# Layer-0 attention front end: hand-ordered weight split, projection and fill schedule driven by letter strings, with K head duplication moved to DMA

A Trainium2 kernel in Tile, reviewed for correctness before it was run.

## The reference

~~~python
import math
import jax, jax.numpy as jnp
from jax import lax
import numpy as np
D_MODEL = 1024
BATCH = 1
SEQ = 256
DEPTH = 2
GRID_W = 64
Q_BLOCK = 128
HEAD_DIM = 64
ROPE_THETA = 10000.0
EPS = 1e-6
NEG_INF = -1e30
A_HEADS = 8
A_KV_HEADS = 2
B_HEADS = 8
B_BRANCHES = ((128, 1), (512, 4), (2048, 16))
NUM_BUCKETS = 32
REL_MAX_DISTANCE = 1024
C_HEADS = 16
C_Q_RANK = 256
C_KV_RANK = 128
C_NOPE_DIM = 64
C_ROPE_DIM = 32
C_V_DIM = 64
D_FF = 4 * D_MODEL
A_Q_W = A_HEADS * HEAD_DIM
A_KV_W = A_KV_HEADS * HEAD_DIM
B_W = B_HEADS * HEAD_DIM
AB_IN_W = A_Q_W + 2 * A_KV_W + 3 * B_W
AB_OUT_IN = A_Q_W + B_W
C_DOWN_W = C_Q_RANK + C_KV_RANK + C_ROPE_DIM
C_QK_DIM = C_NOPE_DIM + C_ROPE_DIM
C_OUT_IN = C_HEADS * C_V_DIM
N_EVEN = (DEPTH + 1) // 2
N_ODD = DEPTH // 2
kernel_name = "hybrid_gqa_dilated_mla_encoder"
def rms_norm(x, g):
    xf = x.astype(jnp.float32)
    y = xf * lax.rsqrt(jnp.mean(xf * xf, axis=-1, keepdims=True) + EPS)
    return (y * g.astype(jnp.float32)).astype(x.dtype)
def rope_angles(pos, dim):
    inv_freq = ROPE_THETA ** (-jnp.arange(0, dim, 2, dtype=jnp.float32) / dim)
    return pos.astype(jnp.float32)[:, None] * inv_freq[None, :]
def apply_rope(x, cos, sin):
    xf = x.astype(jnp.float32)
    half = x.shape[-1] // 2
    x1, x2 = xf[..., :half], xf[..., half:]
    out = jnp.concatenate([x1 * cos - x2 * sin, x2 * cos + x1 * sin], axis=-1)
    return out.astype(x.dtype)
def unblock(o):
    nb, b, q = o.shape[:3]
    return jnp.moveaxis(o, 0, 1).reshape((b, nb * q) + o.shape[3:])
def t5_bucket(rel):
    nb = NUM_BUCKETS // 2
    max_exact = nb // 2
    base = jnp.where(rel > 0, nb, 0)
    n = jnp.abs(rel)
    nf = jnp.maximum(n, 1).astype(jnp.float32)
    large = max_exact + (jnp.log(nf / max_exact) / math.log(REL_MAX_DISTANCE / max_exact)
                         * (nb - max_exact)).astype(jnp.int32)
    large = jnp.minimum(large, nb - 1)
    return base + jnp.where(n < max_exact, n, large)
def gqa_attention(q, k, v):
    b, s = q.shape[:2]
    rep = A_HEADS // A_KV_HEADS
    q = q.reshape(b, s, A_KV_HEADS, rep, HEAD_DIM)
    scale = HEAD_DIM ** -0.5
    def block(i):
        qb = lax.dynamic_slice_in_dim(q, i * Q_BLOCK, Q_BLOCK, axis=1)
        logits = jnp.einsum('bqgrd,bkgd->bgrqk', qb, k).astype(jnp.float32) * scale
        p = jax.nn.softmax(logits, axis=-1).astype(v.dtype)
        return jnp.einsum('bgrqk,bkgd->bqgrd', p, v)
    o = unblock(lax.map(block, jnp.arange(s // Q_BLOCK)))
    return o.reshape(b, s, A_HEADS * HEAD_DIM)
def dilated_attention(q, k, v, rel_bias):
    b, s = q.shape[:2]
    scale = HEAD_DIM ** -0.5
    pad = max((w // (2 * d)) * d for w, d in B_BRANCHES)
    kp = jnp.pad(k, ((0, 0), (pad, pad), (0, 0), (0, 0)))
    vp = jnp.pad(v, ((0, 0), (pad, pad), (0, 0), (0, 0)))
    offsets, biases = [], []
    for w, d in B_BRANCHES:
        n_side = w // (2 * d)
        off = jnp.arange(-n_side, n_side + 1, dtype=jnp.int32) * d
        offsets.append(off)
        biases.append(rel_bias[t5_bucket(off)].astype(jnp.float32).T)
    def block(i):
        t = i * Q_BLOCK + jnp.arange(Q_BLOCK, dtype=jnp.int32)
        qb = lax.dynamic_slice_in_dim(q, i * Q_BLOCK, Q_BLOCK, axis=1)
        outs, lses = [], []
        for off, bias in zip(offsets, biases):
            pos = t[:, None] + off[None, :]
            valid = (pos >= 0) & (pos < s)
            kg = jnp.take(kp, pos + pad, axis=1)
            vg = jnp.take(vp, pos + pad, axis=1)
            logits = jnp.einsum('bqhd,bqkhd->bhqk', qb, kg).astype(jnp.float32) * scale
            logits = jnp.where(valid[None, None], logits + bias[None, :, None, :], NEG_INF)
            m = jnp.max(logits, axis=-1, keepdims=True)
            p = jnp.exp(logits - m)
            l = jnp.sum(p, axis=-1, keepdims=True)
            o = jnp.einsum('bhqk,bqkhd->bqhd', (p / l).astype(vg.dtype), vg)
            outs.append(o.astype(jnp.float32))
            lses.append((m + jnp.log(l))[..., 0])
        wts = jax.nn.softmax(jnp.stack(lses, axis=0), axis=0)
        wts = jnp.transpose(wts, (0, 1, 3, 2))[..., None]
        return jnp.sum(jnp.stack(outs, axis=0) * wts, axis=0).astype(q.dtype)
    o = unblock(lax.map(block, jnp.arange(s // Q_BLOCK)))
    return o.reshape(b, s, B_HEADS * HEAD_DIM)
def mla_attention(xn, w_down, q_norm_g, kv_norm_g, w_uq, w_ukv, cos, sin):
    b, s = xn.shape[:2]
    h = xn @ w_down
    c_q, c_kv, k_r = jnp.split(h, [C_Q_RANK, C_Q_RANK + C_KV_RANK], axis=-1)
    q = (rms_norm(c_q, q_norm_g) @ w_uq).reshape(b, s, C_HEADS, C_QK_DIM)
    q_n, q_r = q[..., :C_NOPE_DIM], q[..., C_NOPE_DIM:]
    q_r = apply_rope(q_r, cos[:, None, :], sin[:, None, :])
    k_r = apply_rope(k_r, cos, sin)
    kv = (rms_norm(c_kv, kv_norm_g) @ w_ukv).reshape(b, s, C_HEADS, C_NOPE_DIM + C_V_DIM)
    k_n, v = kv[..., :C_NOPE_DIM], kv[..., C_NOPE_DIM:]
    scale = C_QK_DIM ** -0.5
    def block(i):
        qnb = lax.dynamic_slice_in_dim(q_n, i * Q_BLOCK, Q_BLOCK, axis=1)
        qrb = lax.dynamic_slice_in_dim(q_r, i * Q_BLOCK, Q_BLOCK, axis=1)
        logits = (jnp.einsum('bqhd,bkhd->bhqk', qnb, k_n)
                  + jnp.einsum('bqhr,bkr->bhqk', qrb, k_r)).astype(jnp.float32) * scale
        p = jax.nn.softmax(logits, axis=-1).astype(v.dtype)
        return jnp.einsum('bhqk,bkhd->bqhd', p, v)
    o = unblock(lax.map(block, jnp.arange(s // Q_BLOCK)))
    return o.reshape(b, s, C_OUT_IN)
def setup_inputs(seed: int = 0) -> dict:
    key = jax.random.key(seed)
    ks = jax.random.split(key, 20)
    f32 = jnp.float32
    def w(k, shape, fan_in):
        return jax.random.normal(k, shape, f32) * (fan_in ** -0.5)
    def g(k, shape):
        return 1.0 + 0.02 * jax.random.normal(k, shape, f32)
    return {
        "x": jax.random.normal(ks[0], (BATCH, SEQ, D_MODEL), f32),
        "norm_mix_g": g(ks[1], (DEPTH, D_MODEL)),
        "norm_mlp_g": g(ks[2], (DEPTH, D_MODEL)),
        "ab_w_in": w(ks[3], (N_EVEN, D_MODEL, AB_IN_W), D_MODEL),
        "a_q_norm_g": g(ks[4], (N_EVEN, HEAD_DIM)),
        "a_k_norm_g": g(ks[5], (N_EVEN, HEAD_DIM)),
        "ab_w_out": w(ks[6], (N_EVEN, AB_OUT_IN, D_MODEL), AB_OUT_IN),
        "rel_bias": 0.2 * jax.random.normal(ks[7], (NUM_BUCKETS, B_HEADS), f32),
        "c_w_down": w(ks[8], (N_ODD, D_MODEL, C_DOWN_W), D_MODEL),
        "c_q_norm_g": g(ks[9], (N_ODD, C_Q_RANK)),
        "c_kv_norm_g": g(ks[10], (N_ODD, C_KV_RANK)),
        "c_w_uq": w(ks[11], (N_ODD, C_Q_RANK, C_HEADS * C_QK_DIM), C_Q_RANK),
        "c_w_ukv": w(ks[12], (N_ODD, C_KV_RANK, C_HEADS * (C_NOPE_DIM + C_V_DIM)), C_KV_RANK),
        "c_w_out": w(ks[13], (N_ODD, C_OUT_IN, D_MODEL), C_OUT_IN),
        "mlp_w1": w(ks[14], (DEPTH, D_MODEL, D_FF), D_MODEL),
        "mlp_w2": w(ks[15], (DEPTH, D_FF, D_MODEL), D_FF),
        "final_norm_g": g(ks[16], (D_MODEL,)),
    }
def reference(x, norm_mix_g, norm_mlp_g, ab_w_in, a_q_norm_g, a_k_norm_g, ab_w_out,
              rel_bias, c_w_down, c_q_norm_g, c_kv_norm_g, c_w_uq, c_w_ukv, c_w_out,
              mlp_w1, mlp_w2, final_norm_g):
    b, s, _ = x.shape
    rows = s // GRID_W
    row = jnp.repeat(jnp.arange(rows, dtype=jnp.int32), GRID_W)
    col = jnp.tile(jnp.arange(GRID_W, dtype=jnp.int32), rows)
    ang_ax = jnp.concatenate([rope_angles(row, HEAD_DIM // 2),
                              rope_angles(col, HEAD_DIM // 2)], axis=-1)
    cos_ax, sin_ax = jnp.cos(ang_ax)[:, None, :], jnp.sin(ang_ax)[:, None, :]
    ang_c = rope_angles(jnp.arange(s, dtype=jnp.int32), C_ROPE_DIM)
    cos_c, sin_c = jnp.cos(ang_c), jnp.sin(ang_c)
    split_ab = np.cumsum([A_Q_W, A_KV_W, A_KV_W, B_W, B_W]).tolist()
    h = x
    for layer in range(DEPTH):
        j = layer // 2
        hn = rms_norm(h, norm_mix_g[layer])
        if layer % 2 == 0:
            proj = hn @ ab_w_in[j]
            qa, ka, va, qb, kb, vb = jnp.split(proj, split_ab, axis=-1)
            qa = rms_norm(qa.reshape(b, s, A_HEADS, HEAD_DIM), a_q_norm_g[j])
            ka = rms_norm(ka.reshape(b, s, A_KV_HEADS, HEAD_DIM), a_k_norm_g[j])
            qa = apply_rope(qa, cos_ax, sin_ax)
            ka = apply_rope(ka, cos_ax, sin_ax)
            va = va.reshape(b, s, A_KV_HEADS, HEAD_DIM)
            o_a = gqa_attention(qa, ka, va)
            o_b = dilated_attention(qb.reshape(b, s, B_HEADS, HEAD_DIM),
                                    kb.reshape(b, s, B_HEADS, HEAD_DIM),
                                    vb.reshape(b, s, B_HEADS, HEAD_DIM), rel_bias)
            mix = jnp.concatenate([o_a, o_b], axis=-1) @ ab_w_out[j]
        else:
            o_c = mla_attention(hn, c_w_down[j], c_q_norm_g[j], c_kv_norm_g[j],
                                c_w_uq[j], c_w_ukv[j], cos_c, sin_c)
            mix = o_c @ c_w_out[j]
        h = h + mix
        hn = rms_norm(h, norm_mlp_g[layer])
        h = h + jnp.square(jax.nn.relu(hn @ mlp_w1[layer])) @ mlp_w2[layer]
    return rms_norm(h, final_norm_g)
_drawn_inputs = setup_inputs
def setup_inputs(seed=0):
    import zlib
    import numpy as np
    out = dict(_drawn_inputs(seed))
    spreads = {}
    factors = {'norm_mix_g': 7.994,
     'a_q_norm_g': 8.0,
     'a_k_norm_g': 8.0,
     'c_q_norm_g': 8.0,
     'c_kv_norm_g': 8.0,
     'final_norm_g': 2.841}
    for name, (base, spread) in spreads.items():
        noise = np.random.default_rng([zlib.crc32(name.encode()), seed]).standard_normal(out[name].shape)
        drawn = base * np.exp(spread * noise) if base else spread * noise
        out[name] = __import__('jax').numpy.asarray(drawn.astype(out[name].dtype))
    for name, factor in factors.items():
        out[name] = (out[name] * factor).astype(out[name].dtype)
    return out
~~~

## The kernel before

This version passed the check below.

Parts that the change does not touch are left out, as marked.

~~~python
import math
from contextlib import ExitStack
from itertools import chain
import numpy as np
import concourse.bass as bass
import concourse.tile as tile
from concourse import mybir
from concourse._compat import with_exitstack
F32 = mybir.dt.float32
F32R = mybir.dt.float32r
BF16 = mybir.dt.bfloat16
AF = mybir.ActivationFunctionType
OP = mybir.AluOpType
AX = mybir.AxisListType
PSUM = bass.MemoryType.PSUM
DRAM = bass.MemoryType.DRAM
P = 128
D = 1024
S = 256
NT = S // P
KT = D // P
GRID_W = 64
EPS = 1e-6
NEG = -1e30
HA = 8
HB = 8
HC = 16
DFF = 4096
CW = 2048
BRANCHES = ((128, 1), (512, 4), (2048, 16))
NUM_BUCKETS = 32
REL_MAX_DISTANCE = 1024
G_MIX, G_MLP, G_CQ, G_CKV = 0, 16, 32, 34
N_G = 36
R_AQ, R_AK, R_FIN = 0, 64, 128
N_R = 128 + D
K_COSA, K_SINA, K_CS, K_KR, K_ID, K_FLIP = 0, 128, 256, 512, 768, 896
N_K = 1024
def shape_constants():
# ... lines 40 to 43 left out
    col = np.tile(np.arange(GRID_W, dtype=f), S // GRID_W)
# ... lines 45 to 77 left out
    oh[NUM_BUCKETS, len(d):] = NEG
    return c, oh
def weight_chunks():
    order = [("qA", 0), ("qA", 1), ("kvA", 0)]
    order += [("qkB", i) for i in range(4)] + [("vB", 0), ("vB", 1)]
    order += [("outA", i) for i in range(4)]
    for l in range(2):
        if l == 1:
            order += [("down", 0), ("down", 1), ("uq", 0), ("uq", 1), ("ukv", 0)]
            order += [("outC", i) for i in range(4)]
        for u in range(17):
            if u < 16:
                order.append((f"w1_{l}", u))
            if u > 0:
                order.append((f"w2_{l}", u - 1))
    return order
RAW_BUFS, W_BUFS, LEAD = 3, 8, 4
N_SPIN = 12
FILL_AB = (("ba", "sb", "ba"),
           ("b", "a"), ("ba", "b"), ("b", "a"), ("ba", "v"), ("bv", ""), ("bv", "v"), ("bv", ""), ("bv", "v"),
           ("bv", ""), ("bv", ""), ("o", ""), ("o", ""), ("o", ""), ("o", ""), ("o", ""), ("o", "oo"))
SHARE_C = (1, 1, 2, 1, 1, 2) + (1,) * 10
SIDE_STEPS = (1, 1, 2, 1, 1, 1, 1, 1, 1)
ORDER = weight_chunks()
N_CH = len(ORDER)
def pack_weights(ab_w_in, ab_w_out, c_w_down, c_w_uq, c_w_ukv, c_w_out, mlp_w1, mlp_w2):
    win, wout = ab_w_in[0], ab_w_out[0]
    def kmajor(w):
        r, c = w.shape
        return w.reshape(r // P, P, c).transpose(1, 0, 2).reshape(P, -1)
    perm = np.concatenate([np.arange(64) + 64 * h for j in range(4) for h in (j, j + 4)])
    qa = win[:, :512][:, perm]
    kva, qb, kb, vb = win[:, 512:768], win[:, 768:1280], win[:, 1280:1792], win[:, 1792:2304]
    wout = np.concatenate([wout[:512][perm], wout[512:]], 0)
    kr = c_w_down[0][:, 384:]
    krs = np.concatenate([kr[:, 16:], kr[:, :16]], 1)
    down = np.concatenate([c_w_down[0][:, :384], krs, krs, kr, kr], 1)
    uq = c_w_uq[0].reshape(256, HC, 96)
    uq = np.concatenate([uq, uq[:, :, 80:96], uq[:, :, 64:80]], 2).reshape(256, HC * 128)
    ukv = c_w_ukv[0].reshape(128, HC, 2, 64).transpose(0, 2, 1, 3).reshape(128, 2048)
    out = np.zeros((N_CH, P, CW), np.float32)
    for i, (name, j) in enumerate(ORDER):
        if name == "qA":
            a = kmajor(qa[512 * j:512 * j + 512])
        elif name == "kvA":
            a = kmajor(kva)
        elif name == "qkB":
            half, which = divmod(j, 2)
            a = kmajor((qb, kb)[which][:, 256 * half:256 * half + 256])
        elif name == "vB":
            a = kmajor(vb[512 * j:512 * j + 512])
        elif name in ("outA", "outC"):
            w = wout if name == "outA" else c_w_out[0]
            kh, c = divmod(j, 2)
            a = kmajor(w[512 * kh:512 * kh + 512, 512 * c:512 * c + 512])
        elif name == "down":
            a = kmajor(down[512 * j:512 * j + 512])
        elif name == "uq":
            a = kmajor(uq[:, 1024 * j:1024 * j + 1024])
        elif name == "ukv":
            a = ukv
        elif name.startswith("w1"):
            a = kmajor(mlp_w1[int(name[3])][:, 256 * j:256 * j + 256])
        else:
            a = kmajor(mlp_w2[int(name[3])][256 * j:256 * j + 256])
        out[i] = a
    return out
@with_exitstack
def encoder(ctx: ExitStack, tc: tile.TileContext, x, xg, wall, grow, const, onehot, relb, out):
    nc = tc.nc
    cp = ctx.enter_context(tc.tile_pool(name="cp", bufs=1))
    wp = ctx.enter_context(tc.tile_pool(name="wp", bufs=1))
    ap = ctx.enter_context(tc.tile_pool(name="ap", bufs=1))
    sp = ctx.enter_context(tc.tile_pool(name="sp", bufs=4))
    ps = ctx.enter_context(tc.tile_pool(name="ps", bufs=1, space=PSUM))
    dp = ctx.enter_context(tc.tile_pool(name="dp", bufs=1, space=DRAM))
    def psum(tag, bufs):
        return ps.tile([P, 512], F32, name=tag, tag=tag, bufs=bufs)
    def mm_bank():
        return psum("mm", 4)
    def s_bank():
        return psum("s", 2)
    def t_bank():
        return psum("o", 2)
    def o_bank():
        return psum("o", 2)
    def small(n, bufs=4):
        return sp.tile([P, n], F32, name=f"sm{n}", tag=f"sm{n}", bufs=bufs)
    def work():
        return sp.tile([P, 512], F32, name="work", tag="work", bufs=5)
    def halves(z):
        return z.rearrange("p (m t) -> p m t", m=2)
    raws, parts, done = {}, {}, set()
    at = {"take": 0, "piece": 0, "quarter": 0}
    def load(i, pieces=1):
        if i >= N_CH:
            return
        raws[i] = wp.tile([P, CW], F32, name="raw", tag="raw", bufs=RAW_BUFS)
        for q in range(pieces):
            s = slice(q * CW // pieces, (q + 1) * CW // pieces)
            nc.sync.dma_start(raws[i][:, s], wall[i, :, s])
    def split_piece(cast=nc.scalar.copy):
        i, q = divmod(at["piece"], 4)
        n = 2 if i >= 5 else 1
        at["piece"] += n
        if q % 2 == 0:
            parts[i, q // 2] = [wp.tile([P, CW // 2], F32R, name=z, tag=z, bufs=W_BUFS) for z in ("whi", "wlo")]
        hi, lo = parts[i, q // 2]
        raw = raws[i][:, 512 * q:512 * (q + n)]
        s = slice(512 * (q % 2), 512 * (q % 2 + n))
        cast = cast(hi[:, s], raw)
        nc.vector.tensor_tensor(lo[:, s], raw, hi[:, s].bitcast(F32), op=OP.subtract)
        if q + n == 4:
            load(i + RAW_BUFS)
        return cast
    def pump(n=2):
        for _ in range(n):
            p = at["piece"]
            if p >= 4 * N_CH or p >= at["quarter"] + LEAD:
                return
            if p % 4 == 0 and p // 4 >= 4 and p // 4 - 4 not in done:
                return
            split_piece()
    def quarter(n=2):
        at["quarter"] += 1
        pump(n)
    def take(name, j, n, whole=True):
        i = at["take"]
        assert ORDER[i] == (name, j), (ORDER[i], name, j)
        at["take"] += 1
        while whole and at["piece"] < 4 * i + 4:
            split_piece()
        def operand(k, c=slice(None)):
            half, kk = divmod(k, n // 2)
            return tuple(z.rearrange("p (k c) -> p k c", k=n // 2)[:, kk, c] for z in parts[i, half])
        return i, operand
    ALL = slice(None)
    def cols(i, n=P):
        return slice(i * n, i * n + n)
    def mm3(out, a, b, first, last):
        (ah, al), (bh, bl) = a, b
        nc.tensor.matmul(out, ah, bh, start=first, stop=False)
        nc.tensor.matmul(out, ah, bl, start=False, stop=False)
        return nc.tensor.matmul(out, al, bh, start=False, stop=last)
    def pair(z, *idx):
        return z[0][idx], z[1][idx]
    def tok(z, k, t):
        return pair(z, ALL, k, cols(t))
    g = cp.tile([P, N_G], F32, name="g")
    xgt = ap.tile([P, N_G + KT * S], F32, name="xgt", tag="OT0")
    def xT(k):
        return xgt[:, N_G + k * S:N_G + k * S + S]
    def load_x(eng, a, b):
        lo, hi = (N_G + k * S if k else 0 for k in (a, b))
        eng.dma_start(xgt[:, lo:hi], xg[:, lo:hi])
    def hold(dma, ins):
        tc.add_manual_dep(dma.ins, ins.ins.name, mybir.DependencyInfo(
# ... lines 235 to 243 left out
    kc = cp.tile([P, N_K], F32, name="kc")
    xh = cp.tile([P, NT, D], F32, name="xh")
    for i in range(2):
        raws[i] = wp.tile([P, CW], F32, name="raw", tag="raw", bufs=RAW_BUFS)
    for q in range(4):
        nc.sync.dma_start(raws[0][:, cols(q, 512)], wall[0, :, cols(q, 512)])
    for q in range(2):
        load_x(nc.sync, 4 + 2 * q, 6 + 2 * q)
        nc.sync.dma_start(raws[1][:, cols(q, 1024)], wall[1, :, cols(q, 1024)])
    ident, flip = kc[:, K_ID:K_ID + P], kc[:, K_FLIP:K_FLIP + P]
    junk = cp.tile([P, 512], BF16, name="junk")
    mhalf = cp.tile([P, 18], F32, name="mhalf")
    nc.gpsimd.memset(mhalf, -0.5)
    ones = cp.tile([P, P], F32, name="ones")
    nc.gpsimd.memset(ones, 1.0)
    hTs = ap.tile([P, KT, 2, S], F32R, name="hTs", tag="hTs")
    hT = [hTs[:, :, i] for i in range(2)]
    def rsqrt(u, n, dst):
        y, z = (small(18)[:, :n] for _ in range(2))
        if len(u.shape) == 3:
            y, z, dst = (v.rearrange("p (t h) -> p t h", t=u.shape[1]) for v in (y, z, dst))
            m = mhalf[:, :n].rearrange("p (t h) -> p t h", t=u.shape[1])
        else:
            m = mhalf[:, :n]
        nc.gpsimd.tensor_tensor(y, u, m, op=OP.pow)
# ... lines 269 to 271 left out
        nc.gpsimd.tensor_tensor(dst, y, z, op=OP.mult)
    def squares(part, t, c):
        nc.scalar.activation(junk, xh[:, t, cols(c, 512)], AF.Square, accum_out=part[:, 2 * c + t:2 * c + t + 1])
    def mean_of(part, u):
        nc.gpsimd.tensor_tensor(u, part[:, 0:2], part[:, 2:4], op=OP.add)
        nc.gpsimd.tensor_scalar(u, u, 1.0 / D, EPS, op0=OP.mult, op1=OP.add)
    def mean_square(name):
        part, u = small(4), cp.tile([P, NT], F32, name=f"u{name}")
# ... lines 280 to 284 left out
    def row_scales(bank, which, columns):
        for t in range(NT):
            dg = sp.tile([P, P], F32, name="dg", tag="dg", bufs=4)
            nc.vector.tensor_scalar(dg, ident, columns(t), None, op0=OP.mult)
            nc.tensor.matmul(bank[:, which * S + t * P:which * S + t * P + P], ones, dg, start=True, stop=True)
    def attention(heads, fill, dst):
# ... lines 291 to 296 left out
        def maxima(h):
            if h < n:
                prob[h] = sp.tile([P, NT, S], F32, name="prob", tag="prob", bufs=3)
# ... lines 300 to 328 left out
        for h in range(n):
# ... lines 330 to 336 left out
            pts[h] = sp.tile([P, 512], F32, name="pts", tag="pts", bufs=3)
# ... lines 338 to 354 left out
    def attention_in_order(heads, fill, dst):
# ... lines 356 to 361 left out
        def maxima(h):
            if h < n:
                prob[h] = sp.tile([P, NT, S], F32, name="prob", tag="prob", bufs=3)
# ... lines 365 to 375 left out
        def turned(h):
# ... lines 377 to 383 left out
            pts[h] = sp.tile([P, 512], F32, name="pts", tag="pts", bufs=3)
# ... lines 385 to 414 left out
        keep(n // 2 - 1, values(n // 2 - 1))
    def scaled_softmax(scale, nscale):
        nb = {}
        def mx(h, sb, p):
            m, nb[h] = small(2), small(2)
            nc.vector.reduce_max(m, halves(sb), axis=AX.X)
            nc.vector.tensor_tensor(nb[h], m, nscale, op=OP.mult)
        def ex(h, sb, p, l):
            for i in range(NT):
                nc.scalar.activation(p[:, i], sb[:, cols(i, S)], AF.Exp, bias=nb[h][:, i:i + 1],
                                     scale=scale[:, i:i + 1], accum_out=l[:, i:i + 1])
        return {"max": mx, "exp": ex, "flip": False}
    def residual(acc, t, c, scale=None):
        dst = xh[:, t, cols(c, 512)]
        with tc.high_priority():
# ... lines 430 to 454 left out
    later = Later()
    def out_first(name, src, acc):
        for c in range(2):
            i, w = take(name, c, 4)
# ... lines 459 to 484 left out
    def mlp(l, final, store):
        h2, down_w = {}, {}
        acc = {}
        with tc.tile_pool(name=f"mlp{l}", bufs=3) as mp:
            if final:
                grw = mp.tile([P, D], F32, name="grw", bufs=1)
                nc.gpsimd.dma_start(grw, bass.AP(tensor=grow.tensor, offset=grow.offset + R_FIN,
                                                 ap=[[0, P], [1, D]]))
            def activate(u, m, bank):
                if m == 0:
                    h2[u] = [mp.tile([P, 2, S], F32R, name=z, tag=z) for z in ("h2h", "h2l")]
# ... lines 496 to 537 left out
            rs2 = cp.tile([P, NT], F32, name=f"rs2{l}")
# ... lines 539 to 566 left out
            for t in range(NT):
                y = mp.tile([P, D], F32, name="y", tag="y", bufs=2)
                sq = small(4)
                def add(acc_part, lo, hi, t=t):
                    dst = xh[:, t, lo:hi]
                    nc.vector.scalar_tensor_tensor(dst, acc_part, rs2[:, t:t + 1], dst, op0=OP.mult, op1=OP.add)
                def square(q, lo, hi, t=t, sq=sq):
                    nc.scalar.activation(junk[:, :hi - lo], xh[:, t, lo:hi], AF.Square, accum_out=sq[:, q:q + 1])
                def gain(eng, lo, hi, t=t, y=y):
                    eng.tensor_tensor(y[:, lo:hi], xh[:, t, lo:hi], grw[:, lo:hi], op=OP.mult)
                down(14, 0, t)
# ... lines 578 to 606 left out
    with tc.tile_pool(name="l0", bufs=1) as lp:
        qA = [lp.tile([P, 4, S], F32R, name=f"qA{s}") for s in range(2)]
        kdA = lp.tile([P, 2, S], F32R, name="kdA")
        klA = lp.tile([P, 2, S], F32R, name="klA")
        vA = lp.tile([P, NT, P], F32, name="vA")
        qB = [lp.tile([P, 4, S], F32R, name=f"qB{s}") for s in range(2)]
        kdB = lp.tile([P, HB, S], F32R, name="kdB")
        klB = lp.tile([P, HB, S], F32R, name="klB")
        vB = lp.tile([P, NT, 512], F32, name="vB")
        early = ap.tile([P, 5 * P], F32, name="early", tag="OT1")
        tab = early[:, :4 * P].rearrange("p (a t e) -> p a t e", a=4, t=NT)
        gaq = early[:, 4 * P:]
        rs_b = lp.tile([P, S], F32, name="rs_b")
        fq = lp.tile([P, HA, NT], F32, name="fq")
        nfq = lp.tile([P, HA, NT], F32, name="nfq")
        rq0 = lp.tile([P, NT], F32, name="rq0")
        rb = lp.tile([NUM_BUCKETS + 1, HB], F32, name="rb")
        OT = [ap.tile([P, KT, S], F32R, name=f"OT{i}", tag=f"OT{i}") for i in range(2)]
        oh = sp.tile([P, 512], F32, name="oh", tag="prob", bufs=3)
# ... lines 626 to 634 left out
        def load_bias(j):
            bias[j] = lp.tile([P, 2, 3 * P], F32, name="bias", tag="bias", bufs=2)
            nc.sync.dma_start(bias[j], bass.AP(tensor=line_d.tensor, offset=line_d.offset + 4 * S * j,
                                               ap=[[1, P], [2 * S, 2], [1, 3 * P]]))
        def rope_a(a, src, heads, i, t):
            b = work()
            v = src.rearrange("p (h e) -> p h e", e=64)
            av, bv = (z[:, :64 * heads].rearrange("p (h e) -> p h e", e=64) for z in (a, b))
            cs, sn = tab[:, i, t], tab[:, i + 1, t]
            nc.vector.tensor_tensor(av, v, cs[:, None, :].to_broadcast([P, heads, 64]), op=OP.mult)
            nc.vector.tensor_tensor(bv[:, :, 0:32], v[:, :, 32:64],
                                    sn[:, None, 0:32].to_broadcast([P, heads, 32]), op=OP.mult)
            nc.vector.tensor_tensor(bv[:, :, 32:64], v[:, :, 0:32],
                                    sn[:, None, 32:64].to_broadcast([P, heads, 32]), op=OP.mult)
            nc.vector.tensor_tensor(a, a, b[:, :64 * heads], op=OP.add)
        def stack(dst, src, col):
            sides = [(s, cols(s, 64), cols(1 - s, 64)) for s in range(2)]
            for s, own, _ in sides:
                nc.scalar.copy(dst[s][own, col[0], col[1]], src[own])
            for s, own, other in sides:
                nc.vector.tensor_tensor(dst[s][other, col[0], col[1]], src[own],
                                        dst[s][own, col[0], col[1]].bitcast(F32), op=OP.subtract)
        sums = sp.tile([P, NT, 10], F32, name="sums", tag="sums", bufs=1)
        st = sp.tile([P, NT, 9], F32, name="st", tag="st", bufs=1)
        fa = lp.tile([P, NT, 9], F32, name="fa")
        kr = sp.tile([P, NT, P], F32, name="kr", tag="pts", bufs=3)
        part, rk = small(4), small(4)
        ua = cp.tile([P, NT], F32, name="ua")
        eu = small(2)
        qr = {}
        def rs0(t):
            return fa[:, t, 8:9]
        def tables():
# ... lines 668 to 678 left out
        def sums_k():
            sk = work()
            for t in range(NT):
                nc.scalar.activation(sk[:, cols(t)], acckv[t][:, :P], AF.Square)
            for t in range(NT):
                nc.vector.reduce_sum(sums[:, t, 8:10], sk[:, cols(t)].rearrange("p (h e) -> p h e", e=64), axis=AX.X)
        def norms():
            mean_of(part, ua)
            nc.gpsimd.tensor_scalar(eu, ua, EPS, None, op0=OP.mult)
            for t in range(NT):
                nc.gpsimd.tensor_scalar(sums[:, t], sums[:, t], 1.0 / 64, eu[:, t:t + 1], op0=OP.mult, op1=OP.add)
            rsqrt(sums[:, :, 8:10], 4, rk)
            nc.gpsimd.tensor_copy(st[:, :, 0:8], sums[:, :, 0:8])
            nc.gpsimd.tensor_copy(st[:, :, 8], ua)
            nc.gpsimd.tensor_tensor(fa, st, mhalf.rearrange("p (t h) -> p t h", t=NT), op=OP.pow)
        def norms_end():
            z = small(18).rearrange("p (t h) -> p t h", t=NT)
            nc.vector.scalar_tensor_tensor(st, st, -0.5, fa, op0=OP.mult, op1=OP.mult)
            nc.vector.tensor_tensor(z, st, fa, op=OP.mult)
            nc.vector.scalar_tensor_tensor(fa, z, 1.5, fa, op0=OP.add, op1=OP.mult)
        def scales():
            f = fa.rearrange("p t h -> p h t")[:, 0:8]
            nc.scalar.activation(rq0, fa[:, :, 8], AF.Copy, scale=0.125)
            nc.scalar.activation(fq, f, AF.Copy, scale=0.125)
            nc.scalar.activation(nfq, f, AF.Copy, scale=-0.125)
        def rope_q(t):
            qr[t] = sp.tile([P, 512], F32, name="qr", tag="prob", bufs=3)
            rope_a(qr[t], acc[t], HA, 0, t)
        def turn_q(t):
            pt = t_bank()
            for j in range(4):
                nc.tensor.transpose(pt[:, cols(j)], qr[t][:, cols(j)], ident)
            stack(qA, pt.rearrange("p (j q) -> p j q", j=4), (ALL, cols(t)))
        def scale_k():
            for t in range(NT):
                for gq in range(2):
                    nc.vector.tensor_scalar(kr[:, t, cols(gq, 64)], kr[:, t, cols(gq, 64)],
                                            rk[:, 2 * t + gq:2 * t + gq + 1], None, op0=OP.mult)
        def turn_k():
            pk = o_bank()
            for t in range(NT):
                nc.tensor.transpose(pk[:, cols(t)], kr[:, t], ident)
            for s in range(2):
                own, other = cols(s, 64), cols(1 - s, 64)
                nc.scalar.copy(kdA[own, s], pk[own, :S])
            for s in range(2):
                own, other = cols(s, 64), cols(1 - s, 64)
                nc.scalar.copy(kdA[other, s], kdA[own, s].bitcast(F32))
            for s in range(2):
                own = cols(s, 64)
                nc.vector.tensor_tensor(klA[own, s], pk[own, :S], kdA[own, s].bitcast(F32), op=OP.subtract)
        def values_a():
            for t in range(NT):
                nc.scalar.activation(vA[:, t], acckv[t][:, P:2 * P], AF.Copy, scale=rs0(t))
        def spread():
            rsp = o_bank()
            row_scales(rsp, 0, rs0)
            nc.scalar.copy(rs_b, rsp[:, :S])
        def qk_b(half):
            i, w = take("qkB", 2 * half, 8)
            pb = mm_bank()
            q = work()
            for t in range(NT):
                for z in range(2):
                    for k in range(4 * z, 4 * z + 4):
                        mm3(pb[:, cols(t, S)], tok(hT, k, t), w(k), k == 0, k == 7)
                    if t + z == 2:
                        done.add(i)
                    quarter()
                    yield
            i, w = take("qkB", 2 * half + 1, 8)
            kb = mm_bank()
            for m in range(2):
                for z in range(2):
                    for k in range(4 * z, 4 * z + 4):
                        mm3(kb[:, cols(m, S)], w(k, cols(m)), pair(hT, ALL, k), k == 0, k == 7)
                    if m + z == 2:
                        done.add(i)
                    quarter()
                    yield
            for t in range(NT):
                nc.scalar.activation(q[:, cols(t, S)], pb[:, cols(t, S)], AF.Copy, scale=rq0[:, t:t + 1])
            yield
            pt = mm_bank()
            for m in range(2):
                for t in range(NT):
                    nc.tensor.transpose(pt[:, m * S + t * P:m * S + t * P + P],
                                        q[:, t * S + m * P:t * S + m * P + P], flip)
            kf = work()
            nc.vector.tensor_tensor(halves(kf), halves(kb), rs_b[:, None, :].to_broadcast([P, 2, S]), op=OP.mult)
            yield
            two = slice(2 * half, 2 * half + 2)
            stack(qB, halves(pt), (two, ALL))
            yield
            sides = [(cols(s, 64), cols(1 - s, 64), slice(4 * half + s, 4 * half + s + 3, 2)) for s in range(2)]
            for own, other, hs in sides:
                nc.scalar.copy(kdB[own, hs], halves(kf[own]))
            yield
            for own, other, hs in sides:
                nc.vector.tensor_tensor(klB[own, hs], halves(kf[own]), kdB[own, hs].bitcast(F32), op=OP.subtract)
            yield
            for own, other, hs in sides:
                nc.scalar.copy(kdB[other, hs], halves(kf[own]))
            yield
        def v_b():
            va = [mm_bank() for _ in range(NT)]
            for j in range(2):
                i, w = take("vB", j, 4)
                for k in range(4):
                    for t in range(NT):
                        mm3(va[t], tok(hT, 4 * j + k, t), w(k), j + k == 0, j * 4 + k == 7)
                    if k == 3:
                        done.add(i)
                    quarter()
                    yield
            for t in range(NT):
                nc.scalar.activation(vB[:, t], va[t], AF.Copy, scale=rs0(t))
            yield
        def scores_two(q, kd, kl, s, j, order):
            def f(sb):
                for i in range(NT):
                    o = sb[:, cols(i, S)]
                    nc.tensor.matmul(o, q[s][:, j, cols(order[i])], kd, start=True, stop=False)
                    nc.tensor.matmul(o, q[s][:, j, cols(order[i])], kl, start=False, stop=True)
            return f
        def head_a(h):
            j, s = divmod(h, 2)
            return {"scores": scores_two(qA, kdA[:, s], klA[:, s], s, j, (0, 1)),
                    "v": lambda c: vA[:, c, cols(s, 64)],
                    **scaled_softmax(fq[:, 2 * j + s], nfq[:, 2 * j + s])}
        def head_b(h):
            j, s = divmod(h, 2)
            nb = {}
            def mx(n, sb, p):
                m, nb[0] = small(2), small(2)
                for i in range(NT):
                    nc.vector.tensor_tensor_reduce(
                        out=p[:, i], in0=sb[:, cols(i, S)], in1=bias[j][:, s, i * P:i * P + S],
                        op0=OP.add, op1=OP.max, scale=1.0, scalar=-3.0e38, accum_out=m[:, i:i + 1])
                nc.vector.tensor_scalar(nb[0], m, -1.0, None, op0=OP.mult)
                if s == 1 and j < 2:
                    load_bias(j + 2)
            def ex(n, sb, p, l):
                for i in range(NT):
                    nc.scalar.activation(p[:, i], p[:, i], AF.Exp, bias=nb[0][:, i:i + 1],
                                         accum_out=l[:, i:i + 1])
            return {"scores": scores_two(qB, kdB[:, h], klB[:, h], s, j, (1, 0)), "max": mx, "exp": ex,
                    "v": lambda c: vB[:, c, cols(h, 64)], "flip": True}
        b0 = qk_b(0)
        acc = [mm_bank() for _ in range(NT)]
        acckv = [mm_bank() for _ in range(NT)]
        with tc.manual_schedule():
            spin = s_bank()
            for _ in range(N_SPIN):
                nc.tensor.matmul(spin, idle[:, :P], idle, start=True, stop=True)
            nc.gpsimd.tensor_copy(g, xgt[:, :N_G])
            for j in range(2):
                i, w = take("qA", j, 4, whole=False)
                for k in range(4):
                    kk = 4 * j + k
                    gc = xgt[:, G_MIX + kk:G_MIX + kk + 1]
                    cast = split_piece(nc.scalar.copy if kk else nc.vector.tensor_copy)
                    if kk == 2:
                        raws[2] = wp.tile([P, CW], F32, name="raw", tag="raw", bufs=RAW_BUFS)
                        hold(nc.sync.dma_start(raws[2], wall[2]), cast)
                        nc.sync.dma_start(kc, const)
                    if kk == 4:
                        nc.sync.dma_start(xh, x.rearrange("(t p) d -> p t d", p=P))
                    nc.scalar.activation(hT[0][:, kk], xT(kk), AF.Copy, scale=gc)
                    nc.vector.scalar_tensor_tensor(hT[1][:, kk], xT(kk), gc, hT[0][:, kk].bitcast(F32),
                                                   op0=OP.mult, op1=OP.subtract)
                    for t in range(NT):
                        mm3(acc[t], tok(hT, kk, t), w(k), kk == 0, kk == 7)
                    at["quarter"] += 1
                done.add(i)
            tables()
            i, w = take("kvA", 0, 8, whole=False)
            def kv(q):
                for k in (2 * q, 2 * q + 1):
                    for t in range(NT):
                        mm3(acckv[t][:, :S], tok(hT, k, t), w(k), k == 0, k == 7)
                if q == 3:
                    done.add(i)
                at["quarter"] += 1
            def split(n):
                for _ in range(n):
                    split_piece()
            split(4)
            for t in range(NT):
                sums_q(t)
            kv(0)
            lines = o_bank()
            nc.tensor.matmul(lines[:HB, :], rb, oh[:NUM_BUCKETS + 1, :], start=True, stop=True)
            split(1)
            rope_q(0)
            kv(1)
            line_d = dp.tile([HB, 2 * S], F32, name="line_d")
            ls = sp.tile([P, 512], F32, name="ls", tag="pts", bufs=3)
            nc.scalar.copy(ls[:HB, :], lines[:HB, :])
            nc.gpsimd.dma_start(line_d, ls[:HB, :])
            split(1)
            squares(part, 0, 0)
            squares(part, 0, 1)
            kv(2)
            split(1)
            squares(part, 1, 0)
            squares(part, 1, 1)
            kv(3)
            rope_q(1)
            sums_k()
            norms()
            split(1)
            next(b0)
            turn_q(0)
            next(b0)
            split(1)
            for t in range(NT):
                rope_a(kr[:, t], acckv[t][:, :P], 2, 2, t)
            split(1)
            turn_q(1)
            next(b0)
            scale_k()
            split(1)
            next(b0)
            norms_end()
            split(1)
            for _ in range(3):
                next(b0)
            values_a()
            turn_k()
            next(b0)
            scales()
            for j in range(2):
                load_bias(j)
            oacc = {}
            streams = {"a": b0, "b": qk_b(1), "v": v_b(), "o": out_first("outA", OT, oacc)}
            def fill(h, part):
                for c in FILL_AB[h + 1][part]:
                    if c == "w":
                        split(1)
                    elif c == "s":
                        spread()
                    else:
                        next(streams[c])
            attention_in_order([head_a(h) for h in range(HA)] + [head_b(h) for h in range(HB)], fill, OT)
            assert all(next(z, None) is None for z in streams.values())
    out_second("outA", OT, oacc, G_MLP)
    mlp(0, False, None)
    with tc.tile_pool(name="l1", bufs=1) as lp:
        cqT = [lp.tile([P, 2, S], F32R, name=f"cqT{i}") for i in range(2)]
        ckT = [lp.tile([P, S], F32R, name=f"ckT{i}") for i in range(2)]
        qT = lp.tile([P, HC, S], F32, name="qT")
        kT = lp.tile([P, HC, S], F32, name="kT")
        vC = lp.tile([P, NT, D], F32, name="vC")
        kra = lp.tile([P, S], F32, name="kra")
        both = lp.tile([P, 2 * NT], F32, name="both")
        sc, nsc = both[:, :NT], both[:, NT:]
        OT = [ap.tile([P, KT, S], F32R, name=f"OT{i}", tag=f"OT{i}") for i in range(2)]
        M_CK, M_CQ0, M_CQ1, M_KR = 2, 0, 1, 3
        pd = {M_CK: s_bank(), M_CQ0: s_bank(), M_CQ1: mm_bank(), M_KR: mm_bank()}
        order = (M_CK, M_CQ0, M_CQ1, M_KR)
        sqs = sp.tile([P, 2, S], F32, name="sqs", tag="prob", bufs=3)
        ckg = sp.tile([P, 2, S], F32, name="ckg", tag="prob", bufs=3)
        def after_down(m):
            v = pd[m][:, :S]
            if m == M_KR:
                nc.scalar.copy(kra, v)
            elif m == M_CK:
                nc.scalar.activation(ckg[:, 0], v, AF.Copy, scale=g[:, G_CKV:G_CKV + 1])
                nc.scalar.activation(ckg[:, 1], v, AF.Square)
            else:
                gc = g[:, G_CQ + m:G_CQ + m + 1]
                nc.scalar.activation(cqT[0][:, m], v, AF.Copy, scale=gc)
                nc.vector.scalar_tensor_tensor(cqT[1][:, m], v, gc, cqT[0][:, m].bitcast(F32),
                                               op0=OP.mult, op1=OP.subtract)
                nc.scalar.activation(sqs[:, m], v, AF.Square)
        u1 = mean_square("c")
        for j in range(2):
            i, w = take("down", j, 4)
            for n, m in enumerate(order):
                for k in range(4):
# ... lines 960 to 963 left out
                if j == 1:
                    after_down(m)
                quarter()
                later.flush()
        def latent():
            pm = o_bank()
            for t in range(NT):
                nc.tensor.matmul(pm[:, t:t + 1], ckg[:, 1, cols(t)], ones[:, 0:1], start=True, stop=True)
            nc.vector.tensor_tensor(sqs[:, 0], sqs[:, 0], sqs[:, 1], op=OP.add)
            for t in range(NT):
                nc.tensor.matmul(pm[:, 2 + t:3 + t], sqs[:, 0, cols(t)], ones[:, 0:1], start=True, stop=True)
            uu, eu, f = small(6), small(2), small(6)
            nc.gpsimd.tensor_scalar(eu, u1, EPS, None, op0=OP.mult)
# ... lines 977 to 979 left out
            rsqrt(uu, 6, f)
            yield
            nc.gpsimd.tensor_scalar(sc, f[:, 2:4], 96.0 ** -0.5, None, op0=OP.mult)
            nc.gpsimd.tensor_scalar(nsc, f[:, 2:4], -(96.0 ** -0.5), None, op0=OP.mult)
            pr = t_bank()
            for which in range(2):
                row_scales(pr, which, lambda t: f[:, 4 * which + t:4 * which + t + 1])
            ckf = work()
            nc.vector.tensor_tensor(ckf[:, :S], ckg[:, 0], pr[:, :S], op=OP.mult)
            nc.scalar.copy(ckT[0], ckf[:, :S])
            nc.vector.tensor_tensor(ckT[1], ckf[:, :S], ckT[0].bitcast(F32), op=OP.subtract)
            tr, krb = work(), work()
            nc.vector.tensor_tensor(tr[:, :S], kc[:, K_KR:K_KR + S], pr[:, S:], op=OP.mult)
            nc.vector.tensor_tensor(krb[64:128, :S], kra[0:64], tr[0:64, :S], op=OP.mult)
            nc.vector.tensor_tensor(kra[64:128], kra[64:128], tr[64:128, :S], op=OP.mult)
            nc.vector.tensor_tensor(kra[64:128], kra[64:128], krb[64:128, :S], op=OP.add)
            yield
        def q_up(j):
            i, w = take("uq", j, 2)
            for hp in range(4):
                pb = mm_bank()
# ... lines 1001 to 1051 left out
        phase = [0]
        def fill(h, part):
            if h < 0 or part == 1 or h >= 16:
                n = 0
# ... lines 1056 to 1060 left out
        def head_c(h):
            def scores(sb):
                for i in range(NT):
                    nc.tensor.matmul(sb[:, cols(i, S)], qT[:, h, cols(i)], kT[:, h], start=True, stop=True)
# ... lines 1065 to 1071 left out
def kernel(x, norm_mix_g, norm_mlp_g, ab_w_in, a_q_norm_g, a_k_norm_g, ab_w_out, rel_bias, c_w_down,
# ... lines 1073 to 1092 left out
    args = [nc.dram_tensor(f"in_{k}", v.shape, mybir.dt.from_np(v.dtype), kind="ExternalInput").ap()
            for k, v in arrays.items()]
    out = nc.dram_tensor("out_0", (S, D), F32, kind="ExternalOutput").ap()
# ... lines 1096 to 1100 left out
~~~

## The change

The change puts the run-up to the layer-0 attention after `norms()`, and the work interleaved with its heads, under explicit strings (`FIRST_B`, `FILL_AB`), so the scalar cast and the vector subtract of each weight piece there can be placed separately. Automatic pumping from `quarter()` is switched off until the manual schedule ends. `scale_k` moves from the vector to the scalar engine, the `spread` diagonals are built early, and the second K copy of `qk_b`, on the scalar engine before, is replaced with a GpSimd DMA from `kdB[own, hs]` to `kdB[other, hs]`. That removes one step from the `qk_b` generator.

~~~diff
--- before.py
+++ after.py
@@ -92,11 +92,12 @@
                 order.append((f"w2_{l}", u - 1))
     return order
 RAW_BUFS, W_BUFS, LEAD = 3, 8, 4
 N_SPIN = 12
-FILL_AB = (("ba", "sb", "ba"),
-           ("b", "a"), ("ba", "b"), ("b", "a"), ("ba", "v"), ("bv", ""), ("bv", "v"), ("bv", ""), ("bv", "v"),
-           ("bv", ""), ("bv", ""), ("o", ""), ("o", ""), ("o", ""), ("o", ""), ("o", ""), ("o", "oo"))
+FIRST_B = "claclqaclclpclrccaxacaalnkduml"
+FILL_AB = (("", "ab", "sbla"),
+           ("b", "cla"), ("ba", "bcl"), ("ba", "cl"), ("ba", "clv"), ("bvcl", ""), ("bvcl", "v"), ("bv", "cl"), ("bvcl", "v"),
+           ("bvcl", ""), ("v", ""), ("ocl", ""), ("o", ""), ("ocl", ""), ("o", ""), ("ocl", ""), ("o", "oo"))
 SHARE_C = (1, 1, 2, 1, 1, 2) + (1,) * 10
 SIDE_STEPS = (1, 1, 2, 1, 1, 1, 1, 1, 1)
 ORDER = weight_chunks()
 N_CH = len(ORDER)
@@ -167,29 +168,34 @@
         return sp.tile([P, 512], F32, name="work", tag="work", bufs=5)
     def halves(z):
         return z.rearrange("p (m t) -> p m t", m=2)
     raws, parts, done = {}, {}, set()
-    at = {"take": 0, "piece": 0, "quarter": 0}
+    at = {"take": 0, "piece": 0, "quarter": 0, "low": [], "hand": True}
     def load(i, pieces=1):
         if i >= N_CH:
             return
         raws[i] = wp.tile([P, CW], F32, name="raw", tag="raw", bufs=RAW_BUFS)
         for q in range(pieces):
             s = slice(q * CW // pieces, (q + 1) * CW // pieces)
             nc.sync.dma_start(raws[i][:, s], wall[i, :, s])
-    def split_piece(cast=nc.scalar.copy):
+    def cast_piece(cast=nc.scalar.copy):
         i, q = divmod(at["piece"], 4)
         n = 2 if i >= 5 else 1
         at["piece"] += n
         if q % 2 == 0:
             parts[i, q // 2] = [wp.tile([P, CW // 2], F32R, name=z, tag=z, bufs=W_BUFS) for z in ("whi", "wlo")]
+        at["low"].append((i, q, n))
+        return cast(parts[i, q // 2][0][:, 512 * (q % 2):512 * (q % 2 + n)], raws[i][:, 512 * q:512 * (q + n)])
+    def low_piece():
+        i, q, n = at["low"].pop(0)
         hi, lo = parts[i, q // 2]
-        raw = raws[i][:, 512 * q:512 * (q + n)]
         s = slice(512 * (q % 2), 512 * (q % 2 + n))
-        cast = cast(hi[:, s], raw)
-        nc.vector.tensor_tensor(lo[:, s], raw, hi[:, s].bitcast(F32), op=OP.subtract)
+        nc.vector.tensor_tensor(lo[:, s], raws[i][:, 512 * q:512 * (q + n)], hi[:, s].bitcast(F32), op=OP.subtract)
         if q + n == 4:
             load(i + RAW_BUFS)
+    def split_piece(cast=nc.scalar.copy):
+        cast = cast_piece(cast)
+        low_piece()
         return cast
     def pump(n=2):
         for _ in range(n):
             p = at["piece"]
@@ -199,9 +205,10 @@
                 return
             split_piece()
     def quarter(n=2):
         at["quarter"] += 1
-        pump(n)
+        if not at["hand"]:
+            pump(n)
     def take(name, j, n, whole=True):
         i = at["take"]
         assert ORDER[i] == (name, j), (ORDER[i], name, j)
         at["take"] += 1
@@ -711,10 +718,10 @@
             stack(qA, pt.rearrange("p (j q) -> p j q", j=4), (ALL, cols(t)))
         def scale_k():
             for t in range(NT):
                 for gq in range(2):
-                    nc.vector.tensor_scalar(kr[:, t, cols(gq, 64)], kr[:, t, cols(gq, 64)],
-                                            rk[:, 2 * t + gq:2 * t + gq + 1], None, op0=OP.mult)
+                    nc.scalar.activation(kr[:, t, cols(gq, 64)], kr[:, t, cols(gq, 64)], AF.Copy,
+                                         scale=rk[:, 2 * t + gq:2 * t + gq + 1])
         def turn_k():
             pk = o_bank()
             for t in range(NT):
                 nc.tensor.transpose(pk[:, cols(t)], kr[:, t], ident)
@@ -729,11 +736,17 @@
                 nc.vector.tensor_tensor(klA[own, s], pk[own, :S], kdA[own, s].bitcast(F32), op=OP.subtract)
         def values_a():
             for t in range(NT):
                 nc.scalar.activation(vA[:, t], acckv[t][:, P:2 * P], AF.Copy, scale=rs0(t))
+        dgs = []
+        def spread_d():
+            for t in range(NT):
+                dgs.append(sp.tile([P, P], F32, name="dg", tag="dg", bufs=4))
+                nc.vector.tensor_scalar(dgs[t], ident, rs0(t), None, op0=OP.mult)
         def spread():
             rsp = o_bank()
-            row_scales(rsp, 0, rs0)
+            for t in range(NT):
+                nc.tensor.matmul(rsp[:, cols(t)], ones, dgs[t], start=True, stop=True)
             nc.scalar.copy(rs_b, rsp[:, :S])
         def qk_b(half):
             i, w = take("qkB", 2 * half, 8)
             pb = mm_bank()
@@ -775,11 +788,9 @@
                 nc.scalar.copy(kdB[own, hs], halves(kf[own]))
             yield
             for own, other, hs in sides:
                 nc.vector.tensor_tensor(klB[own, hs], halves(kf[own]), kdB[own, hs].bitcast(F32), op=OP.subtract)
-            yield
-            for own, other, hs in sides:
-                nc.scalar.copy(kdB[other, hs], halves(kf[own]))
+                nc.gpsimd.dma_start(kdB[other, hs], kdB[own, hs])
             yield
         def v_b():
             va = [mm_bank() for _ in range(NT)]
             for j in range(2):
@@ -886,43 +897,24 @@
             kv(3)
             rope_q(1)
             sums_k()
             norms()
-            split(1)
-            next(b0)
-            turn_q(0)
-            next(b0)
-            split(1)
-            for t in range(NT):
-                rope_a(kr[:, t], acckv[t][:, :P], 2, 2, t)
-            split(1)
-            turn_q(1)
-            next(b0)
-            scale_k()
-            split(1)
-            next(b0)
-            norms_end()
-            split(1)
-            for _ in range(3):
-                next(b0)
-            values_a()
-            turn_k()
-            next(b0)
-            scales()
+            oacc = {}
+            streams = {"a": b0, "b": qk_b(1), "v": v_b(), "o": out_first("outA", OT, oacc)}
+            tools = {"c": cast_piece, "l": low_piece, "d": spread_d, "s": spread, "n": norms_end, "m": scales,
+                     "q": lambda: turn_q(0), "r": lambda: turn_q(1), "k": turn_k, "u": values_a, "x": scale_k,
+                     "p": lambda: [rope_a(kr[:, t], acckv[t][:, :P], 2, 2, t) for t in range(NT)]}
+            def do(text):
+                for c in text:
+                    next(streams[c]) if c in streams else tools[c]()
+            do(FIRST_B)
             for j in range(2):
                 load_bias(j)
-            oacc = {}
-            streams = {"a": b0, "b": qk_b(1), "v": v_b(), "o": out_first("outA", OT, oacc)}
-            def fill(h, part):
-                for c in FILL_AB[h + 1][part]:
-                    if c == "w":
-                        split(1)
-                    elif c == "s":
-                        spread()
-                    else:
-                        next(streams[c])
-            attention_in_order([head_a(h) for h in range(HA)] + [head_b(h) for h in range(HB)], fill, OT)
+            attention_in_order([head_a(h) for h in range(HA)] + [head_b(h) for h in range(HB)],
+                               lambda h, part: do(FILL_AB[h + 1][part]), OT)
             assert all(next(z, None) is None for z in streams.values())
+            assert not at["low"]
+        at["hand"] = False
     out_second("outA", OT, oacc, G_MLP)
     mlp(0, False, None)
     with tc.tile_pool(name="l1", bufs=1) as lp:
         cqT = [lp.tile([P, 2, S], F32R, name=f"cqT{i}") for i in range(2)]
~~~

## The check

The check is the build for the chip, then a run in the instruction-level simulator with its race detector on. The run must end, and the outputs must be finite and agree with the reference within bounds. The ways it can end:

A. it passes
B. a data race: two accesses to the same memory (SBUF, PSUM or DRAM) that nothing orders, a PSUM bank conflict among them
C. a semaphore race: a wait that different increments can meet, or an increment or clear that is not ordered with a wait and can change what the wait sees
D. deadlock or hang: instructions wait on each other for ever, whether the build finds the cycle, the simulator stops, or the run times out
E. NaN or inf turns up in an output or on the way
F. wrong values: finite, but they differ from the reference by more than the check allows
G. a read of memory that was never written or still holds another tile's data, or an access out of bounds
H. the build refuses the kernel: no space, an operand or instruction that the hardware rules do not allow, or a check of the builder such as low-precision accumulation
I. the chip stops the program with an error

## The review, before the run

**Generator steps against letters (least trusted).** `qk_b` is shown in full.
- Its yields after the change are 4 in the q loop, 4 in the k loop, then one each after the `q` activations, the transposes with `kf`, `stack`, the `kdB[own]` copies, and `klB` with the DMA. That is 13; before the change it was 14.
- The old code spent exactly 14 on each half. For "a" it was 8 direct `next(b0)` calls plus 6 letters; for "b" it was 14 letters.
- New "a" letters: `FIRST_B` holds 6. `FILL_AB` holds "ab", "sbla", "cla", "ba", "ba", "ba", which is 6 more. Total 12.
- New "b" letters: "ab", "sbla", "b", "ba", "bcl", "ba", "ba", "bvcl", "bvcl", "bv", "bvcl", "bvcl". Total 12.

Twelve calls stop at the yield after `nc.scalar.copy(kdB[own, hs], ...)`. For both halves, the segment with `klB[own, hs]` and `nc.gpsimd.dma_start(kdB[other, hs], kdB[own, hs])` has not been emitted when attention runs.

The guard does not catch this. `next(z, None) is None` is true for a generator that ends and also for one that yields, because a bare `yield` gives None. The assert itself emits the thirteenth segment, after every head.

**Consequence.** Heads 8 to 15 use `scores_two(qB, kdB[:, h], klB[:, h], ...)`, which contracts all 128 partitions.
- Only 64 partitions of each `kdB[:, h]` have been written; the other 64 have no writer earlier in program order. Tile orders accesses in the order traced, so the late DMA becomes a write after the read and supplies nothing.
- `klB` lacks its computed half as well. Its other half was never written by `qk_b` even before, so hidden setup must initialise at least that part.
- `l0` is the first scoped pool, so the unwritten `kdB` bytes are fresh NaN rather than old data. The first head-8 matmul reads them.

**Weight pieces.** The piece counter is 15 on entry to `FIRST_B`.
- `FIRST_B` has 8 "c" and 7 "l". It ends at piece 26 with (6,0) pending, and "sbla" clears it. All later "c" and "l" are paired, so `assert not at["low"]` holds.
- Chunk 4 lows finish before `take("qkB", 1)`. Chunk 5 lows finish before the first "b". Chunk 6 is complete before the fifth "b" (piece 28). Chunks 7 to 10 are complete before their `take`. Safe.

**whi/wlo slots (8 halves, 4 chunks).** Chunk i is cast only after chunk i−4 is consumed: 6 after kvA, 7 after a4, 8 after a8, 9 after b4, 10 after b8, 11 after v4, 12 after v8. Safe.

**raw slots (3).** `load(6)`, `load(7)` and `load(8)` follow the last lows of chunks 3, 4 and 5. Casting (6,0) early leaves raws 4–6 or 5–7 live, which fits.

**PSUM "mm" banks (4).** pb and kb of "a" replace `acc`. pb of "b" and pt of "a" replace `acckv`, after "p" and "u". kb of "b" replaces pb of "a" after a9. The two `va` banks fit once kb and pt of "a" are released, and pt of "b" takes its own pb slot after b9. No cycle.

**Norm order.** "n" precedes "d", "u" and "m". "s" precedes a10, which reads `rs_b`. a9 follows `scales`. "x" follows "p" and precedes "k". Safe.

**Operands.** `AF.Copy` with a `[P,1]` scale is already used elsewhere. The float32r-to-float32r DMA counts as a cast, which the Trainium skill's page "DMA: Bandwidth & Descriptors" allows only from GpSimd, and GpSimd issues it here. `dgs` needs 2 of 4 slots.

**v and o.** There are 9 "v" letters for 9 steps, and 8 "o" letters, the same as before.

The remaining doubt is how the fault is reported: as an unwritten read, or as the NaN it delivers. Wrong finite values would need `kdB` to be initialised in hidden lines.

A 4%, B 2%, C 1%, D 3%, E 28%, F 6%, G 52%, H 3%, I 1%.

Forecast: G.

## The result

The version read memory that it had not written, or went out of bounds.

~~~text
RuntimeError: Attempt to read data for sbuf tensor kdB_110 (id: 25) accessed memory that's partially uninitialized
~~~

## The repair

A later version passed the same check. Against the failing version:

~~~diff
--- before.py
+++ after.py
@@ -87,22 +87,22 @@
             order += [("outC", i) for i in range(4)]
         for u in range(17):
             if u < 16:
                 order.append((f"w1_{l}", u))
             if u > 0:
                 order.append((f"w2_{l}", u - 1))
     return order
 RAW_BUFS, W_BUFS, LEAD = 3, 8, 4
 N_SPIN = 12
-FIRST_B = "claclqaclclpclrccaxacaalnkduml"
+FIRST_B = "claclqaclclpclrccaxacaaalnkduml"
 FILL_AB = (("", "ab", "sbla"),
            ("b", "cla"), ("ba", "bcl"), ("ba", "cl"), ("ba", "clv"), ("bvcl", ""), ("bvcl", "v"), ("bv", "cl"), ("bvcl", "v"),
-           ("bvcl", ""), ("v", ""), ("ocl", ""), ("o", ""), ("ocl", ""), ("o", ""), ("ocl", ""), ("o", "oo"))
+           ("bvcl", ""), ("bv", ""), ("ocl", ""), ("o", ""), ("ocl", ""), ("o", ""), ("ocl", ""), ("o", "oo"))
 SHARE_C = (1, 1, 2, 1, 1, 2) + (1,) * 10
 SIDE_STEPS = (1, 1, 2, 1, 1, 1, 1, 1, 1)
 ORDER = weight_chunks()
 N_CH = len(ORDER)
 def pack_weights(ab_w_in, ab_w_out, c_w_down, c_w_uq, c_w_ukv, c_w_out, mlp_w1, mlp_w2):
     win, wout = ab_w_in[0], ab_w_out[0]
     def kmajor(w):
         r, c = w.shape
         return w.reshape(r // P, P, c).transpose(1, 0, 2).reshape(P, -1)
@@ -905,19 +905,19 @@
                      "p": lambda: [rope_a(kr[:, t], acckv[t][:, :P], 2, 2, t) for t in range(NT)]}
             def do(text):
                 for c in text:
                     next(streams[c]) if c in streams else tools[c]()
             do(FIRST_B)
             for j in range(2):
                 load_bias(j)
             attention_in_order([head_a(h) for h in range(HA)] + [head_b(h) for h in range(HB)],
                                lambda h, part: do(FILL_AB[h + 1][part]), OT)
-            assert all(next(z, None) is None for z in streams.values())
+            assert all(next(z, "end") == "end" for z in streams.values())
             assert not at["low"]
         at["hand"] = False
     out_second("outA", OT, oacc, G_MLP)
     mlp(0, False, None)
     with tc.tile_pool(name="l1", bufs=1) as lp:
         cqT = [lp.tile([P, 2, S], F32R, name=f"cqT{i}") for i in range(2)]
         ckT = [lp.tile([P, S], F32R, name=f"ckT{i}") for i in range(2)]
         qT = lp.tile([P, HC, S], F32, name="qT")
         kT = lp.tile([P, HC, S], F32, name="kT")
~~~

## Which parts matter

Each of these was run through the same check:

- only the part of the repair at lines 96 to 99 (from `FIRST_B = "claclqaclclpclrccaxacaalnkduml"`) of the failing version: passed the check
- only the part of the repair at lines 914 to 914 (from `assert all(next(z, None) is None for z in streams.values())`) of the failing version: was refused by the build ("AssertionError:  /   line 1089, in kernel: encoder(tc, *args, out) /   line 914, in encoder: assert all(next(z, "end") == "end" for z in streams.values())")

## Why

**The fault.** The step letters for the two `qk_b` streams are one short each.

After the change, `qk_b` has 13 yields:
- 4 in the q loop and 4 in the k loop;
- one each after the `q` activations, the transposes with `kf`, `stack`, the `nc.scalar.copy(kdB[own, hs], ...)` copies, and the final loop.

The final loop holds the `klB[own, hs]` subtract and the new `nc.gpsimd.dma_start(kdB[other, hs], kdB[own, hs])`. It is emitted only by the thirteenth `next`. Before the change there were 14 yields and 14 calls per half. The change removed one yield and two calls.

Letters in the failing version:
- Stream "a": `FIRST_B` has 6. `FILL_AB` has one in each of "ab", "sbla", "cla" and three "ba". The total is 12.
- Stream "b": "ab", "sbla", "b", "ba", "bcl", "ba", "ba", "bvcl", "bvcl", "bv", "bvcl", "bvcl". The total is 12.

**Order of events.** The twelfth call of each half stops after the copies into `kdB[own, hs]`. Head 8 of the attention list is `head_b(0)`. Its scores pass `kdB[:, 0]`, all 128 partitions, to `nc.tensor.matmul(o, q[s][:, j, cols(order[i])], kd, start=True, stop=False)`. For that head, `own` is partitions 0–63, so 64–127 have no writer yet.

The only writer comes later. `assert all(next(z, None) is None for z in streams.values())` advances every stream once more after attention and so emits the missing segment there. Tile follows the order in which the code makes accesses, so that DMA is a write after the matmul's read. Hence the message about `kdB_110`: "partially uninitialized".

The assert cannot notice. A bare `yield` returns None, the same value as the default for an ended generator. The line predates the change and was harmless while the counts matched.

**The repair.**
- Lines 96 to 99 cure it. `FIRST_B` goes from "caal" to "caaal", giving stream "a" 13 calls. The `FILL_AB` entry ("v", "") becomes ("bv", ""), giving stream "b" 13. Both segments are then emitted before the heads that read them. This part alone passed the check.
- Line 914 is a detector, not a cure. Alone it made the build refuse the kernel at that assert, which confirms that at least one stream still had a step left. It silences nothing and makes the miscount visible at build time.

The passing version keeps the DMA duplication itself, the cast and low split, `scale_k` on the scalar engine, `spread_d`, and the switched-off pumping. None of them is the fault.

**Not settled.**
- The message does not name the head. That half 0 fails first follows from code order.
- The two added letters were not run separately. Adding only the "a" would leave heads 12 to 15 reading an unwritten half (not run).
- `klB[own, hs]` was missing by the same count. Whether a left-out line initialises that half of `klB` is not visible, and the run stopped at `kdB`.

## On a chip

By the code, yes: the B heads' score matmuls would contract over 64 `kdB` partitions holding whatever bytes were there, with the `klB` correction not yet computed, and no instruction in the kernel would notice. How wrong the output would be, or whether it would be NaN, depends on those bytes and on the initial state of `klB`; no chip run is shown.

## The review in hindsight

The review named the cause and chose the right letter. The deciding step was counting yields against letters for each stream, 13 against 12, and checking the old count of 14 against 14 as a control.

The second useful step was reading the guard as Python rather than as a promise. It saw that `next(z, None) is None` holds for a live generator, and that the assert itself emits the missing segment after all heads. It then followed the missing segment to the full-partition read in `scores_two`, which gave the tensor and the "partial" nature of the failure.

It left 28% on NaN because it did not settle whether the checker would report the read or the value first. The simulator reported the read. No real flaw shows in the chain that led to the forecast.

## What to carry to other kernels

When a schedule advances generators from strings or tables, recount yields against calls for every stream each time a yield is added or removed. Find what the last segment writes and which later instruction needs it. An end-of-stream assert built on the default of `next` needs a sentinel that the generator cannot yield: with bare yields, `next(z, None) is None` accepts a stream with a step left and also emits that step late, while `next(z, "end") == "end"` refused the same miscount at build time.
